# A change to a kernel

A Trainium2 kernel in raw Bass for eight cores. Each change is traced through the code before it is run; then its result is given, and at the end why.

## The inputs

From the reference program:

~~~python
D_MODEL = 1024
BATCH = 8
SEQ = 2048
DEPTH = 1
DEC_BATCH = 128
DEC_SEQ = 4
PAST_LEN = 16384
PAGE_SIZE = 128
N_META = 16
MIX_W = D_MODEL
POOL_W = MIX_W // 2
CONV_W = MIX_W - POOL_W
POOL_WINDOWS = (2, 4, 8, 16)
N_POOL_GROUPS = len(POOL_WINDOWS)
POOL_GC = POOL_W // N_POOL_GROUPS
POOL_BUF = max(POOL_WINDOWS) - 1
CONV_K = 3
D_FF = 2816
EPS = 1e-6
kernel_name = "hybrid_pool_shortconv_convffn_step"
def setup_inputs(seed: int = 0) -> dict:
    key = jax.random.key(seed)
    ks = jax.random.split(key, 20)
    n = jax.random.normal
    f32 = jnp.float32
    return {
        "x_prompt": n(ks[0], (BATCH, SEQ, D_MODEL), f32),
        "x_sample": n(ks[1], (DEC_BATCH, DEC_SEQ, D_MODEL), f32),
        "state_pool": n(ks[2], (DEPTH, DEC_BATCH, POOL_BUF, POOL_W), f32),
        "state_conv": n(ks[3], (DEPTH, DEC_BATCH, CONV_K - 1, CONV_W), f32),
        "state_ffn": n(ks[4], (DEPTH, DEC_BATCH, CONV_K - 1, 2 * D_FF), f32),
        "meta_tokens": n(ks[5], (N_META, D_MODEL), f32),
        "norm_mix": 1.0 + 0.05 * n(ks[6], (DEPTH, D_MODEL), f32),
        "w_in": n(ks[7], (DEPTH, D_MODEL, POOL_W + 3 * CONV_W), f32) * D_MODEL ** -0.5,
        "w_pool": n(ks[8], (DEPTH, N_POOL_GROUPS, POOL_GC, POOL_GC), f32) * POOL_GC ** -0.5,
        "pool_scale": 1.0 + 0.1 * n(ks[9], (DEPTH, POOL_W), f32),
        "conv_w": n(ks[10], (DEPTH, CONV_K, CONV_W), f32) * CONV_K ** -0.5,
        "w_out": n(ks[11], (DEPTH, MIX_W, D_MODEL), f32) * MIX_W ** -0.5,
        "norm_ffn": 1.0 + 0.05 * n(ks[12], (DEPTH, D_MODEL), f32),
        "w_up": n(ks[13], (DEPTH, D_MODEL, 2 * D_FF), f32) * D_MODEL ** -0.5,
        "ffn_conv_w": n(ks[14], (DEPTH, CONV_K, 2 * D_FF), f32) * CONV_K ** -0.5,
        "ffn_conv_b": 0.02 * n(ks[15], (DEPTH, 2 * D_FF), f32),
        "w_down": n(ks[16], (DEPTH, D_FF, D_MODEL), f32) * D_FF ** -0.5,
        "norm_final": 1.0 + 0.05 * n(ks[17], (D_MODEL,), f32),
    }
~~~

## The kernel

This version passes the check below. Parts that the changes do not touch are left out, as marked.

~~~python
from contextlib import ExitStack
import numpy as np
import concourse.bass as bass
import concourse.mybir as mybir
from concourse.bass_utils import run_bass_kernel_spmd
F32 = mybir.dt.float32
BF16 = mybir.dt.bfloat16
AF = mybir.ActivationFunctionType
ALU = mybir.AluOpType
D = 1024
NCORES = 8
SEQ = 2048
NMETA = 16
NSEQ = 16
# ... lines 15 to 19 left out
DFF = 2816
# ... lines 21 to 23 left out
TW = 512
WINDOWS = (2, 4, 8, 16)
# ... lines 26 to 31 left out
C_G1, C_G2, C_PS, C_CW, C_FW, C_FB, NCST = 0, 8, 16, 20, 32, 164, 208
ENGS = ("pe", "act", "dve", "pool", "sp")
SAME_ENG_DIST = 1 << 30
class Op:
    __slots__ = ("eng", "fn", "deps", "dsem", "idx", "pos", "sig", "signal")
    def __init__(self, eng, fn, deps, dsem, idx):
# ... lines 38 to 40 left out
        self.dsem = dsem
# ... lines 42 to 45 left out
class Prog:
# ... lines 47 to 50 left out
    def op(self, eng, fn, reads=(), writes=(), dsem=None):
        deps = set()
        for k in reads:
            w = self.last_writer.get(k)
            if w is not None:
                deps.add(w)
        for k in writes:
            w = self.last_writer.get(k)
            if w is not None:
                deps.add(w)
            deps.update(self.readers.get(k, ()))
        idx = len(self.ops)
        self.ops.append(Op(eng, fn, deps, dsem, idx))
        for k in reads:
            self.readers.setdefault(k, []).append(idx)
        for k in writes:
            self.last_writer[k] = idx
            self.readers[k] = []
        return idx
    def emit(self, nc, final_wait_ops=()):
# ... lines 71 to 75 left out
        for o in ops:
            for d in o.deps:
                p = ops[d]
                if p.dsem is not None:
# ... lines 80 to 88 left out
        for o in ops:
            if o.dsem is not None:
                if o.dsem not in cnt:
                    dsems.append(o.dsem)
                cnt[o.dsem] = cnt.get(o.dsem, 0) + 16
                o.sig = (o.dsem, cnt[o.dsem])
# ... lines 95 to 98 left out
        with ExitStack() as es:
# ... lines 100 to 103 left out
            def run_stream(ename, eng):
                waited = {}
                for o in streams[ename]:
                    need = {}
                    for d in o.deps:
# ... lines 109 to 111 left out
                        if p.dsem is None and p.eng == o.eng and (o.eng == "pe" or o.pos - p.pos > SAME_ENG_DIST):
# ... lines 113 to 116 left out
                    for s, v in need.items():
                        if waited.get(s, 0) < v:
# ... lines 119 to 121 left out
                    if o.sig is not None:
                        ins.then_inc(sems[o.sig[0]], 16 if o.dsem is not None else 1)
                if ename == "sp":
                    for d in final_wait_ops:
                        s, v = ops[d].sig
                        if waited.get(s, 0) < v:
# ... lines 128 to 144 left out
def build_nc():
# ... lines 146 to 156 left out
    cst = din("cst", [128, NCST])
    gfin = din("gfin", [128, D])
    st_pool = din("st_pool", [128, 4 * NSEQ * 15])
    st_conv = din("st_conv", [128, 4 * NSEQ * 2])
# ... lines 161 to 169 left out
    P = Prog()
    finals = []
    with ExitStack() as es:
# ... lines 173 to 178 left out
        w_down_sb = sb("w_down_sb", [128, NFF, D], BF16)
# ... lines 180 to 187 left out
        xrot = [sb(f"xrot{i}", [128, D]) for i in range(2)]
        hbuf = [sb(f"hbuf{i}", [128, D], BF16) for i in range(3)]
        hT = sb("hT", [128, 8, TW], BF16)
        aT = sb("aT", [128, 8, TW], BF16)
# ... lines 192 to 195 left out
        def sm(shape, keys, dt=F32):
# ... lines 197 to 222 left out
        stc_sb = sb("stc_sb", [128, 4, NSEQ, 2])[:]
# ... lines 224 to 239 left out
        Usave = sb("Usave", [128, 4, 15])
# ... lines 241 to 255 left out
        CV = [carve(514) for _ in range(2)]
        TT = [carve(512) for _ in range(2)]
# ... lines 258 to 270 left out
        T1SET = dict(U=U2, AB=AB2, GC=GC2, TT=TT2, tag="2", wd=[("wdown", q) for q in range(7, 11)])
# ... lines 272 to 275 left out
        def aT_of(s):
            if s == 1:
                return hT, lambda k, i: ("hT", i)
            return aT, lambda k, i: ("aT", k, i)
        EsV = Esave[:].rearrange("p (h c) t -> p h c t", h=2)
        G = [psum(f"G{i}", [128, TW]) for i in range(6)]
        TR = [psum(f"TR{i}", [128, 8, 128], BF16) for i in range(2)]
        TRF = [TR[i][:].rearrange("p a b -> p (a b)").bitcast(F32) for i in range(2)]
        NG = len(G)
# ... lines 285 to 287 left out
        gfree = list(range(NG))
        gref = {}
        def galloc(nref=1):
            assert gfree, "out of PSUM banks (program-order allocation)"
# ... lines 292 to 294 left out
        def gdone(i):
            gref[i] -= 1
            assert gref[i] >= 0
            if gref[i] == 0:
                gfree.append(i)
        def gk(g):
            return ("G", g)
        def gt(g):
            return ("Gt", g)
        def sub(g, k):
            return G[g][:, k * NSM:(k + 1) * NSM]
        S1T = ["arS1_dve", "arS1_pe", "arS1_pool"]
        S3T = ["arS3_act", "arS3_pool"]
        def cc(col):
            return cst_sb[:, col:col + 1]
# ... lines 310 to 314 left out
        x1 = [x1b[:, i, :] for i in range(4)] + [sm_arena[:, 0:D]]
# ... lines 316 to 318 left out
        def load_x1(s, i):
            r = xr_of(s, i)
            r0 = (s * 4 + i) * 128
            extra = []
            if r == NX - 1 and x1_first[0]:
                x1_first[0] = False
                extra = alias_keys_x
            P.op("sp", lambda e: e.dma_start(out=x1[r], in_=xp[r0:r0 + 128, :]),
                 writes=[("x1", r)] + extra, dsem=f"D_x1_{r}")
        load_x1(0, 0)
        P.op("sp", lambda e: e.dma_start(out=cst_sb[:], in_=cst[:, :]), writes=["cst"], dsem="D_cst")
# ... lines 330 to 335 stand in the diff
            return xt1[i - 2], [("wdown", 3 + i)]
# ... lines 337 to 348 stand in the diff
            P.op("sp", lambda e: e.dma_start(out=stf_sb.rearrange("p a b c -> p (a b c)"), in_=st_ffn[:, :]),
                 reads=[("aT", 5, 0)], writes=[("stf", c) for c in range(44)], dsem="D_stf")
        def load_gfin():
            P.op("sp", lambda e: e.dma_start(out=gfin_sb[:], in_=gfin[:, :]), writes=["gfin", ("smscr", 1), ("Um", 2), ("UsN", 2), ("UsH", 2)], dsem="D_gfin")
        def mk_consts(e):
            for g, w in enumerate(WINDOWS):
                e.memset(invcnt[:, g, w - 1:16], 1.0 / w)
                for t in range(w - 1):
                    e.memset(invcnt[:, g, t:t + 1], 1.0 / (t + 1))
# ... lines 358 to 371 left out
        wplan = list(range(NSLOT)) + list(range(8, NSLOT))
        for _ in range(NST - 2):
            wplan += list(range(NSLOT))
        resident = []
        def res_dma(dst, src, key, name):
            resident.append((dst, src, key, name))
        for q in range(4):
            res_dma(w_out_sb[:, 2 * q:2 * q + 2, :].rearrange("p a b -> p (a b)"),
                    w_out[:, q * 2 * D:(q + 1) * 2 * D], [("wo", 2 * q), ("wo", 2 * q + 1)], f"D_wout{q}")
# ... lines 381 to 395 stand in the diff
        alias_done = set()
        def pump(upto=None):
            while plan:
                kind, i = plan[-1]
                if upto is not None and kind == "w" and i >= upto:
                    return
                if kind == "r":
                    plan.pop()
                    dst, src, key, name = resident[i]
                    P.op("pool", lambda e, dst=dst, src=src: e.dma_start(out=dst, in_=src), writes=key, dsem=name)
                    continue
                if not free_slots:
                    return
                plan.pop()
                slot = free_slots.pop(0)
                slot_of[i] = slot
                extra = []
                if NW <= slot < TMP0 and slot not in alias_done:
                    alias_done.add(slot)
                    extra = alias_keys[slot]
# ... lines 416 to 431 stand in the diff
        def norm_stats(src, nrows, junk, junkkey, srckeys, power=False):
            n = nctr[0]
            nctr[0] += 1
            P.op("act", lambda e: e.activation(out=junk, in_=src, func=AF.Square, accum_out=ss_all[0:nrows, n:n + 1]),
                 reads=srckeys, writes=[("ss", n), junkkey])
            if power:
                P.op("pool", lambda e: e.tensor_scalar(out=rs_all[0:nrows, n:n + 1], in0=ss_all[0:nrows, n:n + 1],
                                                       scalar1=1.0 / D, scalar2=EPS, op0=ALU.mult, op1=ALU.add),
# ... lines 440 to 444 left out
            P.op("act", lambda e: e.activation(out=rs_all[0:nrows, n:n + 1], in_=ss_all[0:nrows, n:n + 1], func=AF.Sqrt,
                                               scale=1.0 / D, bias=epst[0:nrows, :]),
# ... lines 447 to 451 left out
        class Steps:
            def __init__(self, *fns):
                self.fns = list(fns)
            def step(self):
                self.fns.pop(0)()
# ... lines 457 to 459 left out
        def norm_transpose(src, nrows, srckeys, hb, hk, dstT, col0, gcol, dstkeys, power=False, act_scale=False):
            hbv = hb[0:nrows, :]
            n = norm_stats(src, nrows, hbv, hk, srckeys, power)
            def scale():
                if act_scale:
                    if not power:
                        norm_recip(n, nrows)
                    P.op("act", lambda e: e.activation(out=hbv, in_=src, func=AF.Copy, scale=rs_all[0:nrows, n:n + 1]),
                         reads=list(srckeys) + [("rs", n)], writes=[hk])
                    return
                if power:
                    P.op("dve", lambda e: e.tensor_scalar(out=hbv, in0=src, scalar1=rs_all[0:nrows, n:n + 1],
                                                          scalar2=None, op0=ALU.mult),
                         reads=list(srckeys) + [("rs", n)], writes=[hk])
                    return
                norm_recip(n, nrows)
                P.op("dve", lambda e: e.tensor_scalar(out=hbv, in0=src, scalar1=rs_all[0:nrows, n:n + 1], scalar2=None,
                                                      op0=ALU.mult),
                     reads=list(srckeys) + [("rs", n)], writes=[hk])
            def turn():
# ... lines 480 to 488 left out
                P.op("dve", lambda e: e.tensor_tensor(
                    out=dstT[:, :, col0:col0 + nrows], in0=tr[:, :, 0:nrows],
                    in1=cst_sb[:, gcol:gcol + 8].unsqueeze(2).to_broadcast([128, 8, nrows]), op=ALU.mult),
                    reads=[trk, "cst"], writes=dstkeys)
                if hk in HKI:
                    hfree.append(HKI[hk])
            return Steps(scale, turn)
# ... lines 496 to 504 left out
        def load_xrot(s, i):
            b = 4 * s + i
            P.op("sp", lambda e: e.dma_start(out=xrot[b % 2][:], in_=xp[b * 128:b * 128 + 128, :]),
                 writes=[("xrot", b % 2)], dsem=f"D_xrot{b % 2}")
        def norm1_block(s, i, power=False, act_scale=False):
            if s == 0:
                src, sk = x1[i], [("x1", i)]
            elif s == 1:
                src, sk = t1_src(i)
            else:
                b = 4 * s + i
                src, sk = xrot[b % 2][:], [("xrot", b % 2)]
            hb, hk = next_hb()
            dst, keys = hT_of(s)
            return norm_transpose(src, 128, sk, hb, hk, dst, i * 128, C_G1, keys(i), power, act_scale)
        def mm_feat(slot, half, rhsT, rhs_keys, ncols, out_ap, g, nk=8, c0=0):
            def f(e):
                for k in range(nk):
                    ins = e.matmul(out_ap, lhsT=wslot[slot][:, k, half * 128:(half + 1) * 128],
                                   rhs=rhsT[:, k, c0:c0 + ncols], start=(k == 0), stop=(k == nk - 1))
                return ins
            P.op("pe", f, reads=[("W", slot)] + rhs_keys, writes=[g] if isinstance(g, tuple) else [gk(g), gt(g)])
# ... lines 527 to 533 stand in the diff
            def __init__(self, s):
                self.s = s
                self.small = (s == 0)
                self.bs = T1SET if s == 1 else T0SET
                self.src, keys = hT_of(s)
                self.keys = keys
                self.hkeys = [k for i in range(4) for k in keys(i)]
                self.slots = {}
                self.hold = []
                self.banks = {}
                self.pi = 0
            def cols(self, pi, slot, c0, c1):
# ... lines 546 to 548 left out
                ks = [k for i in range(c0 // 128, c1 // 128) for k in self.keys(i)]
                for half in range(2):
                    mm_feat(slot, half, self.src, ks, c1 - c0, G[gg[half]][:, c0:c1], gg[half], c0=c0)
            def smalls(self, slot):
                i = trctr[0] % 2
                trctr[0] += 1
                for half in range(2):
                    mm_feat(slot, half, hTs, ["hTs"], NSM, TRF[i][:, half * NSM:(half + 1) * NSM], ("TR", i))
                return i
            def pair(self, slot, free):
                s, small, bs, pi = self.s, self.small, self.bs, self.pi
                self.pi += 1
                pair = S1_PAIRS[pi]
                if pi not in self.banks:
                    self.cols(pi, slot, 0, TW)
                gg = self.banks[pi]
                gsm = self.smalls(slot) if small else None
                for half, (kind, j) in enumerate(pair):
                    self.slots[(kind, j)] = (gg[half], gsm, half)
                if free:
                    release(slot)
                if bs["tag"]:
                    self.flush(pi)
                for half, (kind, j) in sorted(enumerate(pair), key=lambda t: POST_RANK[t[1][0], "v" in (pair[0][0], pair[1][0])]):
                    g = self.slots[(kind, j)][0]
                    if kind == "u":
                        main_u_out(j, g, bs)
                        rest = small_u(j, gsm, half) if small else None
                        fin_u = main_u(s, j, g, bs)
                        at = U_AT[min(s, 2)][j]
# ... lines 579 to 583 left out
                    elif kind == "gc":
                        gc_out(g, gsm if small else None, half, bs)
                    elif kind == "v":
                        rest = small_cv(j, gsm, half) if small else None
                        main_cv(s, j, g, bs)
                        if rest is not None:
                            rest()
                    elif kind == "gb":
                        bj = j % 2
                        dst, dk = aT_of(s)
                        P.op("dve", lambda e, g=g, j=j, bj=bj, dst=dst: e.tensor_tensor(
                            out=dst[:, 4 + j, :], in0=G[g][:, :], in1=bs["TT"][bj], op=ALU.mult),
                            reads=[gk(g), ("TT" + bs["tag"], bj)] + bs["wd"],
# ... lines 597 to 602 left out
                if not bs["tag"]:
# ... lines 604 to 611 left out
        def subT(i, half):
            return TRF[i][:, half * NSM:(half + 1) * NSM]
        def small_u(j, gsm, half):
            W = WINDOWS[j]
# ... lines 616 to 618 left out
            sp_ap = subT(gsm, half)
            P.op("act", lambda e: e.activation(out=um[:, 15:31], in_=sp_ap[:, 0:16], func=AF.Copy),
                 reads=[("TR", gsm), "zeros"], writes=[("Um", b), ("TRt", gsm)])
            P.op("act", lambda e: e.activation(out=us[:, :, 15:19], in_=v3(sp_ap[:, SOFF:NSM]), func=AF.Copy),
                 reads=[("TR", gsm)], writes=[("UsN", b), ("TRt", gsm)])
            P.op("act", lambda e: e.activation(out=Usave[:, j, :], in_=um[:, 16:31], func=AF.Copy),
                 reads=[("Um", b)], writes=[("Usave", j)])
            def rest():
# ... lines 627 to 633 left out
                while m < W:
                    lo = 15 - (W - 2 * m)
                    dst_m, dst_s = Am[sc][si % 2], As[sc][si % 2]
                    def f(e, cur_m=cur_m, cur_s=cur_s, dst_m=dst_m, dst_s=dst_s, m=m, lo=lo):
                        e.tensor_tensor(out=dst_m[:, lo:31], in0=cur_m[:, lo:31], in1=cur_m[:, lo - m:31 - m], op=ALU.add)
                        return e.tensor_tensor(out=dst_s[:, :, lo:19], in0=cur_s[:, :, lo:19],
                                               in1=cur_s[:, :, lo - m:19 - m], op=ALU.add)
# ... lines 641 to 644 left out
                P.op("pool", lambda e, cur_m=cur_m: e.tensor_tensor(out=cur_m[:, 15:31], in0=cur_m[:, 15:31],
                                                                  in1=invcnt[:, j, :], op=ALU.mult),
                     reads=[("smscr", sc), "invcnt"], writes=[("smscr", sc)])
                def comb(e, cur_m=cur_m, cur_s=cur_s):
                    e.tensor_tensor(out=aTs[:, j, 0:16], in0=cur_m[:, 15:31], in1=um[:, 15:31], op=ALU.subtract)
                    return e.scalar_tensor_tensor(out=v3(aTs[:, j, SOFF:NSM]), in0=cur_s[:, :, 15:19], scalar=1.0 / W,
                                                  in1=us[:, :, 15:19], op0=ALU.mult, op1=ALU.subtract)
# ... lines 652 to 656 left out
        def main_u_out(j, g, bs):
            b = j % 2
            u, tag = bs["U"][b], bs["tag"]
            P.op("act", lambda e: e.activation(out=u[:, 15:527], in_=G[g][:, :], func=AF.Copy),
                 reads=[gk(g)] + S3T + bs["wd"], writes=[("UN" + tag, b), gt(g)])
            gdone(g)
        def main_u(s, j, g, bs):
            W = WINDOWS[j]
            b = j % 2
# ... lines 666 to 674 stand in the diff
                cur = u
                m = 1
                si = 0
# ... lines 678 to 700 stand in the diff
                 reads=[gk(g)] + S3T + bs["wd"], writes=["GC" + bs["tag"], gt(g)])
            gdone(g)
            if gsm is not None:
                P.op("act", lambda e: e.activation(out=GCs[:, :], in_=subT(gsm, half), func=AF.Copy),
                     reads=[("TR", gsm)], writes=["GCs", ("TRt", gsm)])
        def small_cv(j, g_v, h_v):
            b = j % 2
            x = Xcv[b]
            t = Tcs[b]
            v_ap = subT(g_v, h_v)
            P.op("dve", lambda e: e.tensor_tensor(out=x[:, :, 2:6], in0=v3(v_ap), in1=v3(GCs[:, :]), op=ALU.mult),
                 reads=[("TR", g_v), "GCs"], writes=[("XcvN", b), ("TRt", g_v)])
            P.op("act", lambda e: e.activation(out=CVsave[:, j, :], in_=x[:, 3, 4:6], func=AF.Copy),
                 reads=[("XcvN", b)], writes=[("CVsave", j)])
            def rest():
                def hist(e):
                    e.tensor_copy(out=x[:, 1:5, 0:2], in_=x[:, 0:4, 4:6])
                    return e.tensor_copy(out=x[:, 5:NQ, 0:2], in_=stc_sb[:, j, :, :])
                P.op("dve", hist, reads=[("XcvN", b), ("stc", j), "zeros"], writes=[("XcvH", b)])
                P.op("pool", lambda e: e.tensor_copy(out=stc_sb[:, j, :, :], in_=x[:, 5:NQ, 4:6]),
                     reads=[("XcvN", b), ("XcvH", b)], writes=[("stc", j)])
                P.op("dve", lambda e: e.tensor_scalar(out=t[:], in0=x[:, :, 0:4], scalar1=cc(C_CW + 3 * j), scalar2=None,
                                                      op0=ALU.mult),
                     reads=[("XcvN", b), ("XcvH", b), "cst"], writes=[("Tcs", b)])
                P.op("dve", lambda e: e.scalar_tensor_tensor(out=t[:], in0=x[:, :, 1:5], scalar=cc(C_CW + 3 * j + 1),
                                                              in1=t[:], op0=ALU.mult, op1=ALU.add),
                     reads=[("XcvN", b), ("XcvH", b), ("Tcs", b)], writes=[("Tcs", b)])
                P.op("dve", lambda e: e.scalar_tensor_tensor(out=t[:], in0=x[:, :, 2:6], scalar=cc(C_CW + 3 * j + 2),
                                                              in1=t[:], op0=ALU.mult, op1=ALU.add),
                     reads=[("XcvN", b), ("Tcs", b)], writes=[("Tcs", b)])
            return rest
        def main_cv(s, j, g_v, bs):
            b = j % 2
            cv = CV[b]
            t = bs["TT"][b]
            gcb = bs["GC"][0]
            tk = ("TT" + bs["tag"], b)
            P.op("act", lambda e: e.activation(out=cv[:, 0:2], in_=CVsave[:, j, :], func=AF.Copy),
                 reads=[("CVsave", j)] + S3T, writes=[("CVH", b)])
            P.op("dve", lambda e: e.tensor_tensor(out=cv[:, 2:514], in0=G[g_v][:, :], in1=gcb, op=ALU.mult),
                 reads=[gk(g_v), "GC" + bs["tag"]] + S3T + bs["wd"], writes=[("CVN", b), gt(g_v), "arS1_dve"])
# ... lines 742 to 750 stand in the diff
            P.op("dve", lambda e: e.scalar_tensor_tensor(out=t, in0=cv[:, 2:514], scalar=cc(C_CW + 3 * j + 2), in1=t,
                                                          op0=ALU.mult, op1=ALU.add),
                 reads=[("CVN", b), tk] + bs["wd"], writes=[tk, "arS1_dve"])
        def mm_tok(lhsT_of_k, lkey_of_k, nrows, wsb, wkeys, korder, ngrp, ga, gb):
            nk = len(korder)
            per = (nk + ngrp - 1) // ngrp
            for gi in range(0, nk, per):
                ks = korder[gi:gi + per]
                def f(e, ks=ks, gi=gi):
                    for n, k in enumerate(ks):
                        first = (gi + n == 0)
                        lastk = (gi + n == nk - 1)
                        e.matmul(G[ga][0:nrows, :], lhsT=lhsT_of_k(k), rhs=wsb[:, k, 0:512], start=first, stop=lastk)
                        ins = e.matmul(G[gb][0:nrows, :], lhsT=lhsT_of_k(k), rhs=wsb[:, k, 512:1024],
                                       start=first, stop=lastk)
                    return ins
                P.op("pe", f, reads=[lkey_of_k(k) for k in ks] + list(wkeys), writes=[gk(ga), gk(gb), gt(ga), gt(gb)])
        def resid(dst, nrows, dkey, ga, gb):
            def f(e):
                e.tensor_tensor(out=dst[0:nrows, 0:512], in0=G[ga][0:nrows, :], in1=dst[0:nrows, 0:512], op=ALU.add)
                return e.tensor_tensor(out=dst[0:nrows, 512:1024], in0=G[gb][0:nrows, :], in1=dst[0:nrows, 512:1024],
# ... lines 772 to 777 left out
        def load_wpool():
            P.op("sp", lambda e: e.dma_start(out=wp_f32, in_=w_pool[:, :]), writes=[("actT", 16, i) for i in range(4)]
                 + [("actT", 17, i) for i in range(4)], dsem="D_wpool")
        def scale_wpool():
            for g in range(4):
                P.op("act", lambda e, g=g: e.activation(out=w_pool_sb[:, g, :], in_=wp_f32[:, g * 128:(g + 1) * 128],
                                                        func=AF.Copy, scale=cc(C_PS + g)),
                     reads=[("actT", 16, 0), ("actT", 17, 0), "cst"], writes=[("wpool", g)])
        def fold(g):
            gab = (galloc(), galloc())
            for h in range(2):
                P.op("pe", lambda e, h=h: e.matmul(G[gab[h]][:, :], lhsT=w_pool_sb[:, g, :],
                                                   rhs=w_out_sb[:, g, h * 512:(h + 1) * 512], start=True, stop=True),
                     reads=[("wpool", g), ("wo", g)], writes=[gk(gab[h]), gt(gab[h])])
            P.op("act", lambda e: e.activation(out=w_out_sb[:, g, 0:512], in_=G[gab[0]][:, :], func=AF.Copy),
                 reads=[gk(gab[0])], writes=[("wo", g), gt(gab[0])])
            P.op("act", lambda e: e.activation(out=w_out_sb[:, g, 512:1024], in_=G[gab[1]][:, :], func=AF.Copy),
# ... lines 795 to 797 left out
        WDOWN_KEYS = [("wdown", q) for q in range(11)]
        def mm_part(lhsT_of_k, lkey_of_k, nrows, wsb, wkeys, ks, first, last, ga, gb):
            def f(e):
                for n, k in enumerate(ks):
                    st, sp = first and n == 0, last and n == len(ks) - 1
                    e.matmul(G[ga][0:nrows, :], lhsT=lhsT_of_k(k), rhs=wsb[:, k, 0:512], start=st, stop=sp)
                    ins = e.matmul(G[gb][0:nrows, :], lhsT=lhsT_of_k(k), rhs=wsb[:, k, 512:1024], start=st, stop=sp)
                return ins
            P.op("pe", f, reads=[lkey_of_k(k) for k in ks] + list(wkeys), writes=[gk(ga), gk(gb), gt(ga), gt(gb)])
        def s2_mm(s, i, ks, first, last, gab):
            src, key = aT_of(s)
            mm_part(lambda k: src[:, k, i * 128:(i + 1) * 128], lambda k: key(k, i), 128, w_out_sb,
# ... lines 810 to 820 left out
        def s2_small_mm(mid):
            ga, gb = galloc(), galloc()
            ks = S2_KORDER[:5]
            mm_part(lambda k: aTs[:, k, 0:NSM], lambda k: ("aTs", k), NSM, w_out_sb, WOUT_KEYS, ks, True, False, ga, gb)
            mid()
            ks = S2_KORDER[5:]
            mm_part(lambda k: aTs[:, k, 0:NSM], lambda k: ("aTs", k), NSM, w_out_sb, WOUT_KEYS, ks, False, True, ga, gb)
            return ga, gb
# ... lines 829 to 833 left out
        def stage3(s, hook=None):
            small = (s == 0)
            last = (s == NST - 1)
            akeys = [("aT", k, i) for k in range(8) for i in range(4)]
# ... lines 838 to 840 left out
            def small_mm(slot):
                i = trctr[0] % 2
                trctr[0] += 1
                for half in range(2):
                    mm_feat(slot, half, aTs, askeys, NSM, TRF[i][:, half * NSM:(half + 1) * NSM], ("TR", i))
                return i
            def post(j, gs, gsm):
# ... lines 848 to 855 left out
                for h in range(2):
                    c, g = cs[h], gs[h]
                    P.op("act", lambda e, tp=tp, g=g, c=c, h=h: e.activation(
                        out=tp[:, h, 2:514], in_=G[g][:, :], func=AF.Identity, scale=cc(C_FW + 3 * c), bias=cc(C_FB + c)),
                        reads=[gk(g), "cst"] + S1T, writes=[kb[h], kt[h], gt(g)])
                def tail():
                    P.op("act", lambda e: e.activation(out=EsV[:, :, j, :], in_=tp[:, :, 512:514], func=AF.Copy),
# ... lines 863 to 865 left out
                    P.op("pool", lambda e: e.tensor_tensor(out=actT[:, j, :], in0=tp[:, 1, 0:512], in1=tp[:, 0, 0:512],
                                                           op=ALU.mult),
                         reads=kh + kb, writes=[("actT", j, i) for i in range(4)] + ["arS3_pool"])
                def rest(gsm=gsm):
                    nonlocal prev_tail
                    if small:
# ... lines 872 to 874 left out
                        P.op("act", lambda e: e.activation(
                            out=tp[:, :, 0:2], in_=tsm[:, :, NMETA // 4, 0:2], func=AF.Copy),
                            reads=[(ktt, 0), (ktt, 1)] + S1T, writes=kh)
                    else:
                        P.op("act", lambda e: e.activation(out=tp[:, :, 0:2], in_=EsV[:, :, j, :], func=AF.Copy),
# ... lines 880 to 882 left out
                    for h in range(2):
                        c, g = cs[h], gs[h]
                        P.op("dve", lambda e, g=g, c=c, h=h: e.scalar_tensor_tensor(
                            out=tp[:, h, 1:513], in0=G[g][:, :], scalar=cc(C_FW + 3 * c + 1), in1=tp[:, h, 1:513],
                            op0=ALU.mult, op1=ALU.add),
                            reads=[gk(g), kh[h], kb[h], kt[h], "cst"], writes=[kh[h], kb[h], kt[h], gt(g)])
                    for h in range(2):
                        c, g = cs[h], gs[h]
                        if last:
                            P.op("dve", lambda e, g=g, c=c: e.tensor_copy(out=OFp[:, c, :], in_=G[g][:, 510:512]),
                                 reads=[gk(g)], writes=[("OFp", c), gt(g)])
                        P.op("dve", lambda e, g=g, c=c, h=h: e.scalar_tensor_tensor(
                            out=tp[:, h, 0:512], in0=G[g][:, :], scalar=cc(C_FW + 3 * c + 2), in1=tp[:, h, 0:512],
                            op0=ALU.mult, op1=ALU.add),
                            reads=[gk(g), kh[h], kb[h], "cst"], writes=[kh[h], kb[h], gt(g)])
                        gdone(g)
                    prev_tail = tail
                    if small:
                        if j + 1 < NFF:
                            small_B(j + 1)
                        small_C(j)
                return rest
            for j in range(NFF):
                slot = nslot
# ... lines 907 to 918 stand in the diff
                for half in range(2):
                    mm_feat(slot, half, aT, akeys, TW, G[gs[half]][:, :], gs[half])
                if small and j == 1:
                    rest = post(j, gs, None)
                    hook(1)
                    small_A(0, small_mm(slot0))
                    release(slot0)
                    small_B(0)
                    rest0(small_mm(slot))
                    nslot = next_weights()
                    gsm = small_mm(nslot)
                    release(slot)
# ... lines 931 to 937 left out
                release(slot)
                post(j, gs, gsm)()
# ... lines 940 to 945 left out
        def small_A(j, gsm):
            x, t, kx, kxh, ktt, cs = small_bufs(j)
            P.op("act", lambda e: e.activation(out=x[:, :, :, 2:6],
                                               in_=TRF[gsm][:, 0:2 * NSM].rearrange("p (h q t) -> p h q t", h=2, t=4),
                                               func=AF.Copy),
# ... lines 951 to 957 left out
        def small_B(j):
            x, t, kx, kxh, ktt, cs = small_bufs(j)
            for h in range(2):
                c = cs[h]
                if h == 1:
                    fn = lambda e, c=c: e.activation(out=t[:, 1], in_=x[:, 1, :, 0:4], func=AF.Identity,
                                                     scale=cc(C_FW + 3 * c), bias=cc(C_FB + c))
                else:
                    fn = lambda e, c=c: e.tensor_scalar(out=t[:, 0], in0=x[:, 0, :, 0:4], scalar1=cc(C_FW + 3 * c),
                                                        scalar2=cc(C_FB + c), op0=ALU.mult, op1=ALU.add)
                P.op(("pool", "act")[h], fn,
                     reads=[kx, kxh, "cst"], writes=[(ktt, h)])
            for tap in (1, 2):
                for h in range(2):
                    c = cs[h]
                    P.op("dve", lambda e, h=h, c=c, tap=tap: e.scalar_tensor_tensor(
                        out=t[:, h], in0=x[:, h, :, tap:tap + 4], scalar=cc(C_FW + 3 * c + tap), in1=t[:, h],
                        op0=ALU.mult, op1=ALU.add),
                        reads=[kx, kxh, (ktt, h), "cst"], writes=[(ktt, h)])
        def small_C(j):
# ... lines 978 to 980 left out
            P.op("pool", lambda e: e.tensor_tensor(out=v3(actTs[:, j, :]), in0=t[:, 1], in1=t[:, 0], op=ALU.mult),
                 reads=[(ktt, 0), (ktt, 1)], writes=[("actTs", j)])
        def final_norm_store(dst, nrows, dkey, junk, junkkey, out_ap, src_rows, dsem):
            n = norm_stats(dst[0:nrows, :], nrows, junk, junkkey, [dkey])
            def out():
# ... lines 986 to 989 left out
                lo, hi = src_rows
                finals.append(P.op("sp", lambda e: e.dma_start(out=out_ap, in_=dst[lo:hi, :]), reads=[dkey], dsem=dsem))
# ... lines 992 to 1006 left out
        def s4_last(s, i):
# ... lines 1008 to 1034 left out
            P.op("act", lambda e: e.activation(out=rs_all[:, n:n + 1], in_=ss_all[:, n + 1:n + 2], func=AF.Sqrt,
                                               scale=1.0 / D, bias=ss_all[:, n:n + 1]),
                 reads=[("ss", n), ("ss", n + 1)], writes=[("rs", n)])
            norm_recip(n, 128)
            for h, eng in ((0, "sp"), (1, "act")):
# ... lines 1040 to 1044 left out
                finals.append(P.op(eng, lambda e, hs_=hs_: e.dma_start(out=yp[r0:r0 + 128, hs_], in_=x[:, hs_]),
                                   reads=[kk], dsem=f"D_yl{h}"))
# ... lines 1047 to 1051 left out
        def window(s):
# ... lines 1053 to 1076 left out
            n2 = []
# ... lines 1078 to 1087 left out
            n2[3].step()
            n2[2].step()
            s4_mm(3, ALLK[8:16], False, False, gab)
            n2[3].step()
            s4_mm(3, ALLK[16:NFF], False, True, gab)
            return lambda: s4_post(s, 3, gab)()
        def window0():
# ... lines 1095 to 1097 left out
            n2 = [s2_post(1, 0, g2)]
            gabs = [(galloc(), galloc()) for _ in range(2)]
            for i in range(2):
                s4_mm(i, ALLK[0:NFF - 3], True, False, gabs[i])
                if i == 0:
                    n2[0].step()
# ... lines 1104 to 1108 left out
            n2[0].step()
# ... lines 1110 to 1113 left out
            pump()
            for i in range(1, 4):
                n2.append(s2_block(1, i))
                if i >= 2:
                    n2[i - 1].step()
                if i >= 3:
                    n2[i - 2].step()
# ... lines 1121 to 1124 left out
            n2[3].step()
            n2[2].step()
            s4_mm(3, ALLK[8:16], False, False, gab)
            n2[3].step()
            s4_mm(3, ALLK[16:NFF], False, True, gab)
            return lambda: s4_post(s, 3, gab)()
        def sample_state_outputs_s1():
            finals.append(P.op("sp", lambda e: e.dma_start(out=o_pool_s[:, :], in_=stp_sb.rearrange("p a b c -> p (a b c)")),
                               reads=[("stp", j) for j in range(4)], dsem="D_o4"))
            finals.append(P.op("sp", lambda e: e.dma_start(out=o_conv_s[:, :], in_=stc_sb.rearrange("p a b c -> p (a b c)")),
                               reads=[("stc", j) for j in range(4)], dsem="D_o5"))
        def sample_state_outputs():
            finals.append(P.op("sp", lambda e: e.dma_start(out=o_ffn_s[:, :], in_=stf_sb.rearrange("p a b c -> p (a b c)")),
                               reads=[("stf", c) for c in range(44)], dsem="D_o6"))
        def prompt_state_outputs():
            finals.append(P.op("sp", lambda e: e.dma_start(out=o_pool_p[:, :], in_=Usave[:].rearrange("p a b -> p (a b)")),
                               reads=[("Usave", j) for j in range(4)], dsem="D_o1"))
            finals.append(P.op("sp", lambda e: e.dma_start(out=o_conv_p[:, :], in_=CVsave[:].rearrange("p a b -> p (a b)")),
                               reads=[("CVsave", j) for j in range(4)], dsem="D_o2"))
            finals.append(P.op("sp", lambda e: e.dma_start(out=o_ffn_p[:, :], in_=OFp[:].rearrange("p a b -> p (a b)")),
                               reads=[("OFp", c) for c in range(44)], dsem="D_o3"))
        P.op("dve", lambda e: e.memset(epst[:], EPS), writes=["epst"])
        P.op("dve", lambda e: e.memset(mhalf[:], -0.5), writes=["mhalf"])
        P.op("act", lambda e: e.activation(out=ss_all[:, 63:64], in_=epst[:], func=AF.Sqrt), reads=["epst"],
             writes=[("ss", 63)])
# ... lines 1150 to 1158 stand in the diff
                    ins = e.matmul(G[5][:, 0:128], lhsT=ident[:], rhs=ident[:], start=True, stop=True)
                return ins
            P.op("pe", f, reads=["ident"], writes=[gk(5), gt(5)])
        keep_busy(48)
        nb = [norm1_block(0, 0), norm1_block(0, 1)]
        nb[0].step()
        nb[1].step()
        nb[0].step()
        keep_busy(8)
# ... lines 1168 to 1173 left out
        S, T = Stage1(0), Stage1(1)
# ... lines 1175 to 1189 left out
        def S_main(pi):
            ws.append(next_weights())
            S.cols(pi, ws[pi], 0, TW)
# ... lines 1193 to 1203 left out
        nt[3].step()
        S_main(3)
        S_pair()
        nt[2].step()
        nt[3].step()
        S.flush(2.5)
        scale_wpool()
        S_pair()
        S_pair()
# ... lines 1213 to 1218 stand in the diff
        load_states_s3()
        load_x1(1, 0)
        T_pair()
        fold(3)
        T_pair()
        n2 = [s2_block(0, 0)]
        T_pair()
        n2.append(s2_block(0, 1))
        n2[0].step()
        T_pair()
        n2[0].step()
        n2.append(s2_block(0, 2))
        n2[1].step()
        n2.append(s2_block(0, 3))
# ... lines 1233 to 1242 stand in the diff
        def n1_scale(i):
            n1s[i].step()
            load_xrot(2 if i < 2 else 3, (i + 2) % 4)
        def n1_turn(i):
            n1s[i].step()
        N1_AT = {}
        for i, j0 in ((0, 2), (1, 4), (2, 9), (3, 11)):
            for fn, dj in ((n1_start, 0), (n1_scale, 2), (n1_turn, 4)):
                N1_AT.setdefault(j0 + dj, []).append((fn, i))
# ... lines 1252 to 1258 stand in the diff
            for fn, i in N1_AT.get(j, ()):
                fn(i)
        for s in range(NST):
            last = (s == NST - 1)
            if s == 0:
                stage3(0, s3_hook)
                sample_state_outputs()
                window0()()
                continue
# ... lines 1268 to 1283 left out
        P.emit(nc, final_wait_ops=finals)
# ... lines 1285 to 1288 left out
def kernel(x_prompt, x_sample, state_pool, state_conv, state_ffn, meta_tokens,
# ... lines 1290 to 1295 left out
    cst = np.zeros((128, NCST), np.float32)
    cst[:, C_G1:C_G1 + 8] = _col(norm_mix[0], 8)
    cst[:, C_G2:C_G2 + 8] = _col(norm_ffn[0], 8)
    cst[:, C_PS:C_PS + 4] = _col(pool_scale[0], 4)
    cw = f(conv_w)[0]
    cst[:, C_CW:C_CW + 12] = cw.reshape(3, 4, 128).transpose(2, 1, 0).reshape(128, 12)
    fw = f(ffn_conv_w)[0]
    cst[:, C_FW:C_FW + 132] = fw.reshape(3, 44, 128).transpose(2, 1, 0).reshape(128, 132)
    cst[:, C_FB:C_FB + 44] = _col(f(ffn_conv_b)[0], 44)
# ... lines 1305 to 1307 left out
    for i, pair in enumerate(S1_PAIRS_G):
        for h, (kind, j) in enumerate(pair):
            c0 = S1_COL[kind] + 128 * j
            w_str[i, :, :, h * 128:(h + 1) * 128] = wi0[:, :, c0:c0 + 128].transpose(1, 0, 2)
    for j in range(NFF):
        for h in range(2):
            c0 = h * DFF + 128 * j
            w_str[8 + j, :, :, h * 128:(h + 1) * 128] = wu0[:, :, c0:c0 + 128].transpose(1, 0, 2)
# ... lines 1316 to 1352 left out
    return tuple(np.ascontiguousarray(o.astype(np.float32)) for o in outs)
~~~

## The check

Each version is built for the chip and then run in the instruction-level simulator with its race detector on. The run must end, and the outputs must be finite and agree with the reference within bounds. A version can fail by a data race, a semaphore race, a deadlock, NaN or inf, wrong values, a read of memory that it has not written, or a refusal by the build. The simulator fills memory that was never written with NaN and refuses most reads of bytes that still belong to an earlier tile.

## Change 1, to the kernel above

~~~diff
--- before.py
+++ after.py
@@ -330,6 +330,8 @@
         for i in range(1, 4):
             load_x1(0, i)
         P.op("sp", lambda e: e.dma_start(out=xs_sb[0:NSM, :], in_=xsm[:, :]), writes=["xs"], dsem="D_xs")
+        P.op("sp", lambda e: e.dma_start(out=stc_sb.rearrange("p a b c -> p (a b c)"), in_=st_conv[:, :]),
+             writes=[("stc", j) for j in range(4)], dsem="D_stc")
         def t1_src(i):
             if i < 2:
                 return xrot[i][:], [("xrot", i)]
@@ -337,12 +339,10 @@
         def load_t1(i):
             dst, keys = t1_src(i)
             P.op("sp", lambda e: e.dma_start(out=dst, in_=xp[(4 + i) * 128:(5 + i) * 128, :]),
-                 reads=[("W", 1)], writes=keys, dsem=f"D_xt1_{i}")
+                 reads=[("W", i // 2)], writes=keys, dsem=f"D_xt1_{i}")
         def load_states_s1():
             for i in range(4):
                 load_t1(i)
-            P.op("sp", lambda e: e.dma_start(out=stc_sb.rearrange("p a b c -> p (a b c)"), in_=st_conv[:, :]),
-                 writes=[("stc", j) for j in range(4)], dsem="D_stc")
             P.op("sp", lambda e: e.dma_start(out=stp_sb.rearrange("p a b c -> p (a b c)"), in_=st_pool[:, :]),
                  writes=[("stp", j) for j in range(4)], dsem="D_stp")
         def load_states_s3():
@@ -381,15 +381,16 @@
         for q in range(11):
             res_dma(w_down_sb[:, 2 * q:2 * q + 2, :].rearrange("p a b -> p (a b)"),
                     w_down[:, q * 2 * D:(q + 1) * 2 * D], [("wdown", q)], f"D_wdown{q}")
-        RES_AFTER = {3: (0, 1), 5: (2, 3), 7: (4,), 13: (9,), 15: (10,), 17: (11,), 20: (12,), 23: (13,), 26: (14,)}
+        RES_AFTER = {4: (0, 1), 5: (2, 3), 7: (4,)}
         TMP0 = NW + 7
+        LATE = list(range(9, 15))
         TMP_RES = {TMP0 + i: 5 + i for i in range(4)}
-        W_AFTER_X = {0: 0, 1: 2}
+        W_AFTER = {0: [("x1", 0)], 1: [("x1", 2)], 2: [("W", 1)], 3: [("xrot", 1)], 4: [("wdown", 6)]}
         plan = []
         for wi in range(len(wplan)):
             plan.append(("w", wi))
             plan += [("r", r) for r in RES_AFTER.get(wi, ())]
-        assert sorted([i for k, i in plan if k == "r"] + list(TMP_RES.values())) == list(range(len(resident)))
+        assert sorted([i for k, i in plan if k == "r"] + list(TMP_RES.values()) + LATE) == list(range(len(resident)))
         plan.reverse()
         free_slots = list(range(NW)) + list(TMP_RES)
         slot_of = {}
@@ -416,16 +417,18 @@
                 t = wplan[i]
                 P.op("pool", lambda e, slot=slot, t=t: e.dma_start(
                     out=wslot[slot].rearrange("p a b -> p (a b)"), in_=w_str[t, :, :]),
-                    reads=[("x1", W_AFTER_X[i])] if i in W_AFTER_X else [], writes=[("W", slot)] + extra, dsem=f"D_w{slot}")
+                    reads=W_AFTER.get(i, []), writes=[("W", slot)] + extra, dsem=f"D_w{slot}")
         wuse = [0]
         def next_weights():
             wi = wuse[0]
             wuse[0] += 1
             return slot_of[wi]
+        def load_res(r, extra=()):
+            dst, src, key, name = resident[r]
+            P.op("pool", lambda e: e.dma_start(out=dst, in_=src), writes=key + list(extra), dsem=name)
         def release(slot):
             if slot in TMP_RES:
-                dst, src, key, name = resident[TMP_RES[slot]]
-                P.op("pool", lambda e: e.dma_start(out=dst, in_=src), writes=key + [("W", slot)], dsem=name)
+                load_res(TMP_RES[slot], [("W", slot)])
                 return
             free_slots.append(slot)
             pump()
@@ -527,7 +530,7 @@
         S1_PAIRS = S1_PAIRS_G
         POST_RANK = {("u", False): 0, ("u", True): 0, ("gb", True): 1, ("v", True): 2, ("gc", True): 3, ("gc", False): 1,
                      ("gb", False): 2}
-        U_AT = ({3: (2.5, 1, 4), 2: (3, 2, 5), 1: (4, 4, 8), 0: (7, 7, 8)}, {3: (1,), 2: (2,), 1: (4,), 0: (8,)},
+        U_AT = ({3: (2.5, 1, 4), 2: (4, 2, 5), 1: (5, 4, 8), 0: (7, 7, 8)}, {3: (1,), 2: (2,), 1: (4,), 0: (8,)},
                 {3: (0,), 2: (1,), 1: (4,), 0: (7,)})
         T0SET = dict(U=U, AB=AB, GC=GC, TT=TT, tag="", wd=[])
         class Stage1:
@@ -666,9 +669,9 @@
             u, tag, ab = bs["U"][b], bs["tag"], "AB" + bs["tag"]
             dst_a, dk = aT_of(s)
             P.op("act", lambda e: e.activation(out=u[:, 0:15], in_=Usave[:, j, :], func=AF.Copy),
-                 reads=[("Usave", j)] + S3T, writes=[("UH" + tag, b)])
+                 reads=[("Usave", j)] + S3T + bs["wd"], writes=[("UH" + tag, b)])
             P.op("act", lambda e: e.activation(out=Usave[:, j, :], in_=u[:, 512:527], func=AF.Copy),
-                 reads=[("UN" + tag, b)], writes=[("Usave", j), "arS1_pool"])
+                 reads=[("UN" + tag, b)] + bs["wd"], writes=[("Usave", j), "arS1_pool"])
             uk = [("UH" + tag, b), ("UN" + tag, b)]
             cell = [u]
             def adds():
@@ -678,23 +681,20 @@
                 while m < W:
                     lo = 15 - (W - 2 * m)
                     dst = bs["AB"][si % 2]
-                    P.op("pool" if tag else "dve", lambda e, cur=cur, dst=dst, m=m, lo=lo: e.tensor_tensor(
+                    P.op("dve", lambda e, cur=cur, dst=dst, m=m, lo=lo: e.tensor_tensor(
                         out=dst[:, lo:527], in0=cur[:, lo:527], in1=cur[:, lo - m:527 - m], op=ALU.add),
-                        reads=uk + [ab] + S3T + bs["wd"], writes=[ab] + ([] if tag else ["arS1_dve"]))
+                        reads=uk + [ab] + S3T + bs["wd"], writes=[ab, "arS1_dve"])
                     cur = dst
                     m *= 2
                     si += 1
                 cell[0] = cur
             def sums():
-                if not tag:
-                    adds()
+                adds()
                 cur = cell[0]
                 P.op("dve", lambda e: e.scalar_tensor_tensor(
                     out=dst_a[:, j, :], in0=cur[:, 15:527], scalar=1.0 / W, in1=u[:, 15:527], op0=ALU.mult,
                     op1=ALU.subtract),
                     reads=[ab, ("UN" + tag, b)] + S3T + bs["wd"], writes=[dk(j, i) for i in range(4)] + ["arS1_dve"])
-            if tag:
-                adds()
             return sums
         def gc_out(g, gsm, half, bs):
             P.op("act", lambda e: e.activation(out=bs["GC"][0], in_=G[g][:, :], func=AF.Copy),
@@ -742,9 +742,13 @@
             gdone(g_v)
             P.op("act", lambda e: e.activation(out=CVsave[:, j, :], in_=cv[:, 512:514], func=AF.Copy),
                  reads=[("CVN", b)], writes=[("CVsave", j), "arS1_pool"])
-            P.op("dve", lambda e: e.tensor_scalar(out=t, in0=cv[:, 0:512], scalar1=cc(C_CW + 3 * j), scalar2=None,
-                                                  op0=ALU.mult),
-                 reads=[("CVN", b), ("CVH", b), "cst"] + S3T + bs["wd"], writes=[tk])
+            if s < 2:
+                P.op("act", lambda e: e.activation(out=t, in_=cv[:, 0:512], func=AF.Copy, scale=cc(C_CW + 3 * j)),
+                     reads=[("CVN", b), ("CVH", b), "cst"] + S3T + bs["wd"], writes=[tk])
+            else:
+                P.op("dve", lambda e: e.tensor_scalar(out=t, in0=cv[:, 0:512], scalar1=cc(C_CW + 3 * j), scalar2=None,
+                                                      op0=ALU.mult),
+                     reads=[("CVN", b), ("CVH", b), "cst"] + S3T + bs["wd"], writes=[tk])
             P.op("dve", lambda e: e.scalar_tensor_tensor(out=t, in0=cv[:, 1:513], scalar=cc(C_CW + 3 * j + 1), in1=t,
                                                           op0=ALU.mult, op1=ALU.add),
                  reads=[("CVN", b), ("CVH", b), tk] + bs["wd"], writes=[tk])
@@ -907,12 +911,8 @@
                 gs = [galloc(), galloc()]
                 if small and j == 0:
                     for half in range(2):
-                        mm_feat(slot, half, aT, [("aT", k, i) for k in range(8) for i in range(3)], 384,
-                                G[gs[half]][:, 0:384], gs[half])
+                        mm_feat(slot, half, aT, akeys, TW, G[gs[half]][:, :], gs[half])
                     hook(0)
-                    for half in range(2):
-                        mm_feat(slot, half, aT, [("aT", k, 3) for k in range(8)], 128,
-                                G[gs[half]][:, 384:512], gs[half], c0=384)
                     slot0, rest0 = slot, post(0, gs, None)
                     nslot = next_weights()
                     continue
@@ -1150,9 +1150,10 @@
         mk_ident()
         pump(1)
         P.op("pool", mk_consts, writes=["invcnt", "zeros", ("smscr", 1), ("Um", 2)] + [("aTs", k) for k in range(8)])
-        pump()
+        pump(2)
         load_states_s1()
         load_wpool()
+        pump()
         def keep_busy(n):
             def f(e):
                 for _ in range(n):
@@ -1213,6 +1214,9 @@
         for i in range(3):
             T_pair()
             fold(i)
+            if i == 0:
+                load_res(9)
+                load_res(10)
             S_pair()
         S.flush(8)
         sample_state_outputs_s1()
@@ -1233,10 +1237,13 @@
         n2[1].step()
         n2[2].step()
         T_pair()
+        n2[3].step()
+        n2[2].step()
         load_gfin()
-        gab_s = s2_small_mm(n2[2].step)
-        n2[3].step()
+        gab_s = s2_small_mm(n2[3].step)
         T.flush(8)
+        for r in LATE[2:]:
+            load_res(r)
         n1s = {}
         def n1_start(i):
             n1s[i] = norm1_block(2, i, True, True)
@@ -1252,7 +1259,6 @@
         def s3_hook(j):
             if j == 0:
                 n2.append(s2_small_post(*gab_s))
-                n2[3]()
             elif j == 1:
                 n2[4]()
         def n1_hook(j):
~~~

### Trace

1. The hunks in order.
 - The stc load moves from `load_states_s1` to just after the `xs` load.
 - `load_t1` waits on ("W", i // 2) instead of ("W", 1).
 - `RES_AFTER` shrinks to {4: (0, 1), 5: (2, 3), 7: (4,)}, with `LATE` = 9..14 and `W_AFTER` for transfers 0..4.
 - The stream DMA reads `W_AFTER.get(i, [])`, and `load_res` is factored out.
 - `U_AT` for s=0 moves j=2 from 3 to 4 and j=1 from 4 to 5.
 - `main_u` adds bs["wd"] to two ACT reads, and the pool adds go to DVE.
 - `main_cv` puts its first tap on ACT for s < 2.
 - `stage3` j=0 issues its matmuls whole.
 - `pump(2)` comes before the loads and `pump()` after them.
 - `load_res(9)` and `load_res(10)` follow fold(0); `LATE[2:]` follows T.flush(8).
 - n2 steps are reordered, and `n2[3]()` leaves the hook.

2. Resident count. `w_out` gives indices 0..3 and `w_down` q=0..10 gives 4..14, so 15 in all. RES_AFTER yields 0,1,2,3,4; TMP_RES yields 5..8; LATE yields 9..14. Sorted, that is 0..14, so the assert holds. 9 is wdown 5, 10 is wdown 6, 11..14 are wdown 7..10.

3. Does each `W_AFTER` key have a writer before its reader? `op` skips a key with no last writer, so a missing one would only lose ordering. Transfers 0 and 1 read x1 keys loaded earlier on sp. Transfer 2 reads ("W", 1), written by transfer 1. Transfer 3 reads ("xrot", 1), written in `load_states_s1`. `pump(2)` stops at i >= 2, so transfers 2 onward are recorded after `load_states_s1`, and xrot 1 has a writer.

4. Can transfer 4's wait cycle? Its key is ("wdown", 6). `t1_src(3)` returns [("wdown", 6)], so `load_t1(3)` is the last writer then. `load_t1(3)` reads ("W", 3 // 2) = ("W", 1), satisfied by transfer 1, which waits for x1 2. `load_t1(1)` reads ("W", 0). The sp queue holds x1 and xs, then stc, then t1 0..3; none waits on transfers 2 to 4. No cycle closes here.

5. These gates are recorded as reads. Later writes of ("xrot", 1), and `load_res(10)` which writes ("wdown", 6), therefore wait for transfers 3 and 4. Both are early on Pool, so those waits resolve.

6. stc moved earlier. It writes all four ("stc", j) keys on D_stc, and sp starts it before the first x1 blocks have necessarily landed. `stc_sb` has its own allocation, `sb("stc_sb", ...)`, so no arena overlap. `small_cv` reads ("stc", j) later. The def order inside build is fine, since `stc_sb` exists already.

7. Late residents versus T1SET. The T1SET buffers live under wdown 7..10 (`wd=[("wdown", q) for q in range(7, 11)]`), and indices 11..14 carry exactly those. Previously RES_AFTER issued them by transfer counts 17..26; now they are issued after `T.flush(8)`. Every T user must be recorded as a reader of wd before that point. The diff adds bs["wd"] to the U history copy and the Usave copy, where `main_u_out`, the adds, sums, `gc_out`, the DVE product and the ACT tap already carry it. The `gb` reader carries it too. In `main_cv`, the tap-1 and tap-2 operations also carry it. So each load waits for all readers in `self.readers`.

8. Are any T operations recorded after the load? Flush(8) covers the last U_AT entry for s=1, j=0's, in {3:1, 2:2, 1:4, 0:8}; the earlier ones are flushed inside T's own pairs. `T_pair` calls: three in the loop, then T_pair, T_pair, T_pair, T_pair, T_pair, which is eight, the last before `load_gfin`. The final gb products are recorded inside pair. The body of pair's tail `if not bs["tag"]` is skipped for T. Nothing of T remains.

9. Indices 9 and 10 (wdown 5 and 6) are loaded after fold(0). wdown 5 and 6 are used as xt1 blocks for T's norm 1: `xt1[i - 2], [("wdown", 3 + i)]`, i = 2, 3. Norm1 for stage 1 must be fully recorded before: `nt[3].step()` twice precedes the S_pair calls and the loop. `nt[3].step()` with norm_stats at creation gives scale then turn, and the scale's read of src is recorded by then. `load_res` therefore waits for those readers. Its Pool position cannot block what it needs, because the norm work comes before it.

10. Does any Pool FIFO wait close a cycle with `LATE[2:]`? Those Pool DMAs wait for T's ACT and DVE reads. T's wd operations that read S3T find no writer of it yet, since only `stage3` writes it and comes later. T now has no Pool work of its own, which removes the risk of Pool adds queued behind something. T weights for the remaining pairs were pumped earlier. Stage3 weight transfers recorded before LATE precede it and wait for released slots, that is, earlier matmuls and, for slots 0 and 1, the early DMAs gated on ("W", 0) and ("W", 1). Transfers recorded after follow finished T work.

11. Do stage 3 or 4 read wdown before the write is recorded? `s4_mm` uses WDOWN_KEYS in `window0`, after stage3(0). The TMP_RES releases 5..8 (wdown 1..4) go through the plan: slots TMP0..TMP0+3 are released after transfer use. `release` still writes key + [("W", slot)]. `load_res` evaluates dst and src as function locals, so the lambda captures are per call.

12. Transfer 4 and residents 0,1. They move from after 3 to after 4. `fold(0)` reads ("wo", 0), which is written before, since `pump()` consumes the plan in order with at least 5 slots: NW plus four temporary slots start free. Is the plan possibly stuck before resident 3 or 4, at transfers 5 and 7? NW is not printed, but the old plan had the same 5 and 7 entries and the free_slots list is unchanged.

13. U_AT for s=0. j=2 uses small tuple (4,2,5) and j=1 (5,4,8): the first entry is when `sums` or similar is flushed. U buffers are j % 2: j=3 and j=1 share U[1], j=2 and j=0 share U[0]. Could `sums` of j=3 (2.5) read U[1] after j=1's ACT overwrites it? It is flushed at 2.5, before. For j=2 at 4, j=0's `main_u_out` must be recorded after that. j=0 flushes at 7, and the pair list is left out, though s=2 places j=1 at 4 and j=0 at 7. For s=0, j=1 at 5 matches its pair by 4. What of j=1's own use of AB? `sums` now runs adds at flush for both sets, reading uk at that moment. For T, j=2 flushes at 2, j=0 at 8, so the same spacing as S holds with the printed s ≥ 2 entries 1, 4, 7 being close. T's banks are unaffected, since `gdone(g)` is in `main_u_out`.

14. T adds on DVE: `U2` and `AB2` are SBUF carves, and `tensor_tensor` is legal there; per-op keys [ab] serialise them. Does `adds` now clobber AB2 between a T sum and its reader? adds and sums are consecutive. Writing "arS1_dve" makes stage3's S1T readers wait.

15. The ACT tap in `main_cv`: out t from cv[:, 0:512] with an AP scale and Copy, like `scale_wpool`. Its key is tk, but it writes no arS1 key. The following DVE tap reads tk, and the last tap writes "arS1_dve", so stage3 users wait behind it transitively. The next CV write to ("CVN", b) waits for this reader.

16. Whole j=0 matmul: akeys includes ("aT", k, 3), written by s2 and n2[3].
 - Before, `n2[3]()` in hook(0) supplied block 3's final turn, and the last 128 columns followed it.
 - Now n2[3] steps: `n2[3].step()`, `n2[2].step()`, then `n2[3].step` as mid.
 - n2[2] earlier had one step, then its second. Before: n2[3] had one step then `()`, so two; now two. All turns precede stage3.
 - hb buffers: n2[2] and n2[3] release in turn, so pressure falls.

17. PSUM banks: `s2_small_mm` holds two G banks with stage3 j=0's two; unchanged. j=0's matmul opens start/stop whole over 512 columns, one bank.
 - The block-3 turn uses TR and trctr, and sits between two parts of the small accumulation, in different banks.
 - `n2[3]` scale before load_gfin: gfin writes ("smscr", 1), ("Um", 2), unrelated.

18. Weighing: every moved load keeps writer, key and readers. The riskiest access is the LATE load over T1SET's arena, closed by `+ bs["wd"]` on all T operations and by `T.flush(8)` before the loop. The next is Pool FIFO blocking on gates, closed because the sp loads they wait for need nothing on Pool but transfers 0 and 1, which come first. The unseen bodies of flush and the S1 pair list leave some doubt about the shifted U_AT times. The forecast is a pass.

Verdict before the run: it passes the check (chance of passing: 77 in 100).

### Result

The version passed the check.

## Why change 1 passed

A near version failed with a data race:

~~~text
RaceCondition: Single-core race (core 0)
WRITE(w_down_sb) without proper synchronization with prior op READ(w_down_sb) which is Activation instruction #117, but this WRITE is only synchronized with Activation instructions through #116. The current op is SDMA packets on SWDGE queue 0 (qPoolDynamic) engines 0,1,2,3,4,5,6,7,8,9,10,11,12,13,14,15 (#23 on engine 0).
Prior Instruction I-4633 : ACT Activation out=[dt.float32@Usave_set:[[60, 128], [1, 15]]] in=[dt.float32@w_down_sb_set+7680:[[11264, 128], [1, 15]], 0, 1, 0] func=ActivationFunctionType.Copy  update:S[E_act]++1
[cut]
~~~

From that version to this one:

~~~diff
--- before.py
+++ after.py
@@ -670,7 +670,7 @@
             dst_a, dk = aT_of(s)
             P.op("act", lambda e: e.activation(out=u[:, 0:15], in_=Usave[:, j, :], func=AF.Copy),
-                 reads=[("Usave", j)] + S3T, writes=[("UH" + tag, b)])
+                 reads=[("Usave", j)] + S3T + bs["wd"], writes=[("UH" + tag, b)])
             P.op("act", lambda e: e.activation(out=Usave[:, j, :], in_=u[:, 512:527], func=AF.Copy),
-                 reads=[("UN" + tag, b)], writes=[("Usave", j), "arS1_pool"])
+                 reads=[("UN" + tag, b)] + bs["wd"], writes=[("Usave", j), "arS1_pool"])
             uk = [("UH" + tag, b), ("UN" + tag, b)]
             cell = [u]
~~~

The riskiest place is the T set's arena. `U2` lies inside `w_down_sb` under wdown 7..10, and `for r in LATE[2:]: load_res(r)` now refills it right after `T.flush(8)`. The code's rule decides: `Prog.op` orders a write only against readers recorded under the same key, here `("wdown", q)`.

In the near version both Activation copies of `main_u` lacked `bs["wd"]`. The message names the pair: a qPoolDynamic write to `w_down_sb`, and Activation #117 reading offset 7680 into `Usave`. In fp32 words 7680 is bf16 element 15360, row 15, hence wdown 7, resident 11, the first of `LATE[2:]`. The output has no offset, so this is j=0's save copy. The write waited only through #116. No DVE add depends on the save, so nothing carried it. Adding `bs["wd"]` records the copy as a reader, and the DMA waits for it.

The history copy writes the head that the DVE adds read through `uk`, and those adds carry the wd keys, so it was likely covered transitively. No run isolates it.

The kernel before the change had the same bare save copy. Resident 11 then came after transfer 17 in the plan, likely behind slot waits on later stage 3 matmuls. NW is not printed, so that is unproved.

On a chip. No chip run of this version is shown, and a pass in the simulator leaves that open.

The trace in hindsight. The forecast was right. Step 7 decided it: it named the new `bs["wd"]` on both copies and tied it to `self.readers`. It did not single out the save copy as the one read with no dependent operation that carries a wd key. Step 9, "`nt[3].step()` twice precedes the S_pair calls", is false: one `S_pair()` stands between the two, though both precede the loop. Step 11, "The TMP_RES releases 5..8 (wdown 1..4) go through the plan", is false: `release` records those loads itself through `load_res`, and the `assert` counts them apart from the plan's "r" entries. Step 18, "`+ bs["wd"]` on all T operations", is false: the `CVH` and `CVsave` copies lack it, and touch only `CV`. Steps 10, 11 and 13 leaned on left-out lines: the slots and alias keys, the body of `s4_mm`, and flush with the pair list. The pass settles the doubt over the `U_AT` times, in the simulator only.

To carry over. When a DMA that refills borrowed memory is moved earlier, list every operation that touches the borrowed bytes and check that each carries the refill's key, above all side copies whose result no later keyed operation needs.
